# A change to a kernel

A Trainium2 kernel in raw Bass. Each change is traced through the code before it is run; then its result is given, and at the end why.

## The inputs

From the reference program:

~~~python
D_MODEL = 1024
BATCH = 1
SEQ = 512
DEPTH = 2
DEC_BATCH = 1
DEC_SEQ = 256
PAST_LEN = 128
N_MIXERS = 2
N_A = (DEPTH + 1) // 2
N_B = DEPTH // 2
CHUNK = 64
EPS = 1e-6
MLSTM_HEADS = 4
MLSTM_QK = D_MODEL // 2
MLSTM_V = D_MODEL
MLSTM_DK = MLSTM_QK // MLSTM_HEADS
MLSTM_DV = MLSTM_V // MLSTM_HEADS
MLSTM_IN = 2 * MLSTM_QK + 2 * MLSTM_V + 4 * MLSTM_HEADS
M_INIT = -1e30
GLA_HEADS = 4
GLA_K = D_MODEL // 2
GLA_V = D_MODEL
GLA_DK = GLA_K // GLA_HEADS
GLA_DV = GLA_V // GLA_HEADS
GLA_RANK = 16
GLA_TAU = 16.0
GLA_IN = 2 * GLA_K + 2 * GLA_V + 2 * GLA_RANK
D_FF = ((8 * D_MODEL // 3 + 255) // 256) * 256
kernel_name = "bidir_mlstm_gla_hybrid_encoder"
_drawn_inputs = setup_inputs
def setup_inputs(seed: int = 0) -> dict:
    key = jax.random.key(seed)
    ks = jax.random.split(key, 20)
    f32 = jnp.float32
    nrm = lambda k, s, sc: jax.random.normal(k, s, f32) * sc
    gate_offset = jnp.repeat(jnp.array([0.0, 3.0, 0.0, 3.0], f32), MLSTM_HEADS)
    return {
        "x_prompt": nrm(ks[0], (BATCH, SEQ, D_MODEL), 1.0),
        "x_sample": nrm(ks[1], (DEC_BATCH, DEC_SEQ, D_MODEL), 1.0),
        "norm_mix_g": 1.0 + nrm(ks[2], (DEPTH, D_MODEL), 0.02),
        "norm_ffn_g": 1.0 + nrm(ks[3], (DEPTH, D_MODEL), 0.02),
        "norm_final_g": 1.0 + nrm(ks[4], (D_MODEL,), 0.02),
        "mlstm_w_in": nrm(ks[5], (N_A, D_MODEL, MLSTM_IN), D_MODEL ** -0.5),
        "mlstm_b_gate": gate_offset + nrm(ks[6], (N_A, 4 * MLSTM_HEADS), 0.1),
        "mlstm_head_g": 1.0 + nrm(ks[7], (N_A, MLSTM_V), 0.02),
        "mlstm_w_out": nrm(ks[8], (N_A, MLSTM_V, D_MODEL), MLSTM_V ** -0.5),
        "gla_w_in": nrm(ks[9], (N_B, D_MODEL, GLA_IN), D_MODEL ** -0.5),
        "gla_w_a2": nrm(ks[10], (N_B, 2, GLA_RANK, GLA_K), GLA_RANK ** -0.5),
        "gla_b_a": nrm(ks[11], (N_B, 2, GLA_K), 0.1),
        "gla_head_g": 1.0 + nrm(ks[12], (N_B, GLA_V), 0.02),
        "gla_w_out": nrm(ks[13], (N_B, GLA_V, D_MODEL), GLA_V ** -0.5),
        "ffn_w_gu": nrm(ks[14], (DEPTH, D_MODEL, 2 * D_FF), D_MODEL ** -0.5),
        "ffn_w_down": nrm(ks[15], (DEPTH, D_FF, D_MODEL), D_FF ** -0.5),
    }
def setup_inputs(seed=0):
    import zlib
    import numpy as np
    out = dict(_drawn_inputs(seed))
    spreads = {}
    factors = {'norm_ffn_g': 2.774,
     'norm_final_g': 2.872,
     'mlstm_head_g': 3.997,
     'gla_b_a': 2.954,
     'gla_head_g': 6.312}
    for name, (base, spread) in spreads.items():
        noise = np.random.default_rng([zlib.crc32(name.encode()), seed]).standard_normal(out[name].shape)
        drawn = base * np.exp(spread * noise) if base else spread * noise
        out[name] = __import__('jax').numpy.asarray(drawn.astype(out[name].dtype))
    for name, factor in factors.items():
        out[name] = (out[name] * factor).astype(out[name].dtype)
    return out
~~~

## The kernel

This version passes the check below. Parts that the changes do not touch are left out, as marked.

~~~python
from contextlib import ExitStack
import concourse.bass as bass
from concourse import mybir
F32 = mybir.dt.float32
F32R = mybir.dt.float32r
ALU = mybir.AluOpType
ACT = mybir.ActivationFunctionType
P = 128
SEQS = (512, 256)
T = sum(SEQS)
HT = T // 2
TT = T // P
D = 1024
KC = D // P
# ... lines 15 to 19 left out
W = 256
EPS = 1e-6
M_INIT = -1e30
# ... lines 23 to 29 stand in the diff
PDN = tuple(p + nb // 2 for p, nb in zip(PGU, BLOCKS))
# ... lines 31 to 36 stand in the diff
X_ACT = (4, 5)
X_TAKEN = {i: n + 1 for n, i in enumerate(i for i in range(2 * KC) if i not in X_ACT)}
NORM_S = (0, 32, 48, 80)
Y_S = (16, 64)
FIRST_T = (0, 0, 0, 0, 4, 4)
LAST_T = (3, 3, 3, 3, 5, 5)
# ... lines 43 to 45 left out
GATE_BANK = 4
# ... lines 47 to 60 left out
def offsets():
    out, at = {}, [0, 0]
# ... lines 63 to 69 left out
def build(nc, x_prompt, x_sample, norm_mix_g, norm_ffn_g, norm_final_g,
# ... lines 71 to 77 left out
    with ExitStack() as ctx:
# ... lines 79 to 99 left out
        raw, w_hi, w_lo = zip(slot_0, slot_1)
# ... lines 101 to 104 left out
        ht = sb("ht", [P, 4, HT])
# ... lines 106 to 113 left out
        sq_sum = sb("sq_sum", [P, 2, HT])
# ... lines 115 to 139 left out
        h_hi = sb("h_hi", [P, KC, T], F32R)
        h_lo = sb("h_lo", [P, KC, T], F32R)
# ... lines 142 to 149 left out
        HR = -(-HV // 4) * 4
        with ExitStack() as r:
            xs = sb("xs", [P, TT, D], F32, r)
        with ExitStack() as r:
            y_parts = sb("y_parts", [P, NH, HR], F32R, r)
        qkv = sb("qkv", [P, NH, HR])
        with ExitStack() as r:
# ... lines 157 to 164 left out
            with ExitStack() as r2:
                sg = sb("sg", [P, 4, HT], F32, r2)
                at = sb("at", [P, 4, HT], F32, r2)
                w_a2_raw = sb("w_a2_raw", [96, 2, QK], F32, r2)
        o_gate = sb("o_gate", [P, KC, T])
        bank = [ctx.enter_context(nc.psum_tensor(f"bank{i}", [P, 512], F32)) for i in range(8)]
        halves = [slice(0, HT), slice(HT, T)]
# ... lines 172 to 189 left out
        def h_chunk(c, half):
            return qkv[:, c // 2, (2 + c % 2) * T:(3 + c % 2) * T][:, halves[half]]
        def t_parts(n):
            def row(r):
                return y_parts[:, r, 0:2 * T].rearrange("p (a t) -> p a t", a=4)
# ... lines 195 to 201 stand in the diff
        x_loaded = [sem(f"x_loaded{t}") for t in range(TT)]
        vec_loaded, bias_loaded, a2_loaded = sem("vec_loaded"), sem("bias_loaded"), sem("a2_loaded")
        gate_w_loaded = sem("gate_w_loaded")
# ... lines 205 to 210 left out
        w_hi_ready, w_lo_ready = sem("w_hi_ready"), sem("w_lo_ready")
        mm_done = [sem(f"mm_done{s}") for s in range(2)]
        taken = [sem(f"taken{s}") for s in range(2)]
# ... lines 214 to 216 left out
        sq_mul, sq_acc = sem("sq_mul"), sem("sq_acc")
        ss_done, ln_done, rstd_done = sem("ss_done"), sem("ln_done"), sem("rstd_done")
        ht_ready, hi_ready, lo_ready = sem("ht_ready"), sem("hi_ready"), sem("lo_ready")
# ... lines 220 to 224 left out
        a_hi_done, a_ready = sem("a_hi_done"), sem("a_ready")
# ... lines 226 to 242 left out
        op_sum, op_hi, op_lo, p_done = sem("op_sum"), sem("op_hi"), sem("op_lo"), sem("p_done")
        p_copied, c_read, s_act, at_done = sem("p_copied"), sem("c_read"), sem("s_act"), sem("at_done")
        group_sq, t_sum, t_hi, t_lo = sem("group_sq"), sem("t_sum"), sem("t_hi"), sem("t_lo")
# ... lines 246 to 248 left out
        def _(sp):
            def load_x(t):
                src = x_prompt[0, t * P:(t + 1) * P, :] if t < 4 else x_sample[0, (t - 4) * P:(t - 3) * P, :]
# ... lines 252 to 341 left out
        def _(pe):
            def mm(out, lhsT, rhs, start, stop):
                return nc.tensor.matmul(out, lhsT, rhs, start=start, stop=stop)
            def side_by_side(groups, parts, half, kdim, before=None, k_from=0, k_end=True):
# ... lines 346 to 355 left out
                        last = mm(out, wl(k), r0, False, end)
                        if end:
                            lasts.append(last)
# ... lines 359 to 365 stand in the diff
            def of_tile(s, g):
                cs = slice(g % 2 * P, (g % 2 + 1) * P)
                return bank[4 * s + g][:, 0:HT], lambda k: w_hi[s][:, k, cs], lambda k: w_lo[s][:, k, cs]
            def tile_group(s, g, parts, kdim, before=None):
                last, = side_by_side([of_tile(s, g)], parts, g // 2, kdim, before)
                last.then_inc(mm_done[s], 1)
            def tile_seq(q, s, parts, kdim, before=(None,) * 4, hook=None):
                hook = hook or {}
                tile_begin(q, s)
                for g in range(4):
                    tile_group(s, g, parts, kdim, before[g])
                    if g in hook:
                        hook[g]()
            def sum_squares(e, half):
                pe.wait_ge(sq_acc, 16 * e - 2 + 2 * half)
# ... lines 381 to 385 left out
            def fast_tile(q, s, sp, L=None):
# ... lines 387 to 398 left out
                pe.wait_ge(taken[s], 4 * q)
                pe.wait_ge(op_lo, 6 * u + 1)
                product(0, 0, *h_parts(0, 0)).then_inc(p_done, 1)
                if L is not None:
                    pe.wait_ge(t_lo, 4 * L + 1)
                pe.wait_ge(op_lo, 6 * u + 2)
                product(1, 1, *t_parts(2)).then_inc(p_done, 1)
                if L is not None:
                    pe.wait_ge(t_lo, 4 * L + 2)
                pe.wait_ge(op_lo, 6 * u + 3)
                product(2, 2, *t_parts(3)).then_inc(p_done, 1)
# ... lines 410 to 421 stand in the diff
                pe.wait_ge(c_read, 6 * u + 2)
                product(6, 2, *h_parts(1, 1)).then_inc(mm_done[s], 4)
# ... lines 424 to 721 left out
            for L in range(2):
# ... lines 723 to 811 left out
                def first_sum(q, e):
                    pe.wait_ge(taken[0], 4 * (q + 1))
                    sum_squares(e, 0)
                tile_seq(q + 1, 0, y_of, KC)
                tile_seq(q + 1, 1, y_of, KC, hook={2: lambda: first_sum(q + 1, e + 1)})
                for b, nb in enumerate(BLOCKS):
                    n_pairs = nb // 2
                    start = 0
                    if b == 0:
                        q = q0 + PGU[0]
                        for half in range(2):
                            for s in range(2):
                                if half == 0:
                                    tile_begin(q, s)
                                gs = (2 * half, 2 * half + 1)
                                if s == 0:
                                    for last in side_by_side([of_tile(0, g) for g in gs], h_of, half, KC,
# ... lines 829 to 863 stand in the diff
                    pe.wait_ge(last_sq, 1)
                for t in range(3 * half, 3 * half + 3):
                    ts = slice((t - 3 * half) * P, (t - 3 * half + 1) * P)
                    out = bank[0 if half == 0 else 5][:, t:t + 1]
                    last = mm(out, sq_sum[:, half, ts], ones[:, 0:1], True, half == 0)
# ... lines 869 to 871 left out
            pe.wait_ge(taken[0], 8 * PAIRS)
            token_sums(0)
            for n in range(2 * TT):
                t, hf = divmod(n, 2)
                pe.wait_ge(fin_scaled, 12 + t // 3 * 2 + 2 if hf else 12)
                if n == 3:
                    pe.wait_ge(taken[1], 8 * PAIRS)
# ... lines 879 to 886 left out
        def _(act):
            def split(q, s, wait=True, nb=KC):
                act.wait_ge(raw_loaded[s], 16 * (q + 1))
                if wait:
                    act.wait_ge(mm_done[s], 4 * q)
                nc.scalar.copy(w_hi[s][:, 0:nb, :], raw[s][:, 0:nb, :]).then_inc(w_hi_ready, 1)
# ... lines 893 to 897 left out
            def take_gate(L, u):
                h, g = divmod(u, 4)
                src = take(PAIRS * L + PO + h // 2, h % 2, g, GATE_BANK)
# ... lines 901 to 906 left out
            def high(s, out, src=None):
                act.wait_ge(ht_ready, s + 1)
                nc.scalar.copy(out, ht[:, s % 4, :] if src is None else src).then_inc(hi_ready, 1)
            def fast_high(q, s, u, j, after_plain=False):
                if j == 0:
                    act.wait_ge(raw_loaded[s], 16 * (q + 1))
                if after_plain:
                    act.wait_ge(mm_done[j // 4], 4 * q)
                elif j < 6:
                    act.wait_ge(p_done, 6 * (u - 1) + j + 1)
                else:
                    act.wait_ge(mm_done[1 - s], 4 * q + 4 * s)
                if j == 1:
                    act.wait_ge(op_sum, 4 * u + 3)
# ... lines 921 to 927 stand in the diff
                    plain = nb is not None and s == 1
                    if u:
                        act.wait_ge(c_read, 6 * u - 3)
                    act.wait_ge(p_done, 6 * u + 1)
                    nc.scalar.copy(u_tmp[:, 0, :], bank[4 * s][:, 0:HT]).then_inc(p_copied, 1)
                    if not plain:
                        fast_high(nq, ns, u + 1, 0)
                        fast_high(nq, ns, u + 1, 1)
                        fast_high(nq, ns, u + 1, 2)
# ... lines 937 to 961 stand in the diff
                act.wait_ge(t_sum, 4 * L + (4 if n == 4 else 3))
# ... lines 963 to 983 stand in the diff
                act.wait_ge(ss_done, 2 * e + half + 1)
                nc.scalar.activation(rstd[:, half, :], bank[3 * half if e else 7][:, 0:HT], ACT.Ln,
# ... lines 986 to 988 left out
            def norm_high(e, half, chunks=range(KC)):
                for c in chunks:
                    high(NORM_S[e] + 8 * half + c, h_hi[:, c, halves[half]],
                         h_chunk(c, half) if e % 2 else None)
            def squares(q, e, ns):
                for n in ns:
                    i, s, g = n // 8, n // 4 % 2, n % 4
                    c = 4 * i + 2 * s + g % 2
                    act.wait_ge(taken[s], 4 * (q + i) + g + 1)
                    src = xT[:, c, halves[g // 2]]
                    if c == 0:
# ... lines 1000 to 1014 stand in the diff
            def y_high(L, h, g):
                high(Y_S[L] + 4 * h + g, y_hi[2 * h + g % 2][:, halves[g // 2]])
            def take(q, s, g, b=None):
                act.wait_ge(mm_done[s], 4 * q + (g + 1))
                return bank[4 * s + g if b is None else b][:, 0:HT]
# ... lines 1020 to 1240 left out
            for L in range(2):
                q0 = PAIRS * L
                for kind in range(2):
                    q = q0 + kind
                    for s in range(2):
                        for g in range(4):
                            h = 2 * s + g % 2
                            src = take(q, s, g)
# ... lines 1249 to 1290 left out
                split(q0 + POUT + 1, 1)
                split(q0 + PGU[0], 0)
                norm(2 * L + 1, q0 + PGU[0])
                for b, nb in enumerate(BLOCKS):
                    n_pairs = nb // 2
# ... lines 1296 to 1302 stand in the diff
                        src = gate_raw[:, :, :].rearrange("p k (b r) -> p k b r", b=1)
                        dst = g_hi[:, :, :].rearrange("p k (b r) -> p k b r", b=4)[:, :, 0:3, :]
                        nc.scalar.copy(dst, src.to_broadcast([P, KC, 3, 2 * RANK])).then_inc(gw_hi, 1)
                    if L == 0 and b == 1:
                        act.wait_ge(a2_loaded, 16 * 6)
                        act.wait_ge(gw_lo, 3)
                        nc.scalar.copy(w_a2[:, :, :], w_a2_raw[:, :, :]).then_inc(a2_split, 1)
# ... lines 1310 to 1316 stand in the diff
                        log_exp_table()
                        squares(q, 2 * L + 2, range(0, 4))
                        split(q + 1, 0, nb=nb)
                        squares(q, 2 * L + 2, range(4, 8))
# ... lines 1321 to 1345 left out
        def _(dve):
            V = nc.vector
            def split(q, s, nb=KC):
                dve.wait_ge(w_hi_ready, 2 * q + s + 1)
                V.tensor_tensor(w_lo[s][:, 0:nb, :], raw[s][:, 0:nb, :], w_hi[s][:, 0:nb, :].bitcast(F32),
                                ALU.subtract).then_inc(w_lo_ready, 1)
# ... lines 1352 to 1358 left out
            def fast_sums(q, s, u, e=None):
                if e is not None:
                    dve.wait_ge(ss_done, 2 * e + 2)
                dve.wait_ge(raw_loaded[s], 16 * (q + 1))
                if u:
                    dve.wait_ge(op_lo, 6 * u - 3)
                    dve.wait_ge(op_sum, 4 * u)
                V.tensor_tensor(s_tmp[:, 0, :, :], w_block(s, 0, 0), w_block(s, 1, 0), ALU.subtract).then_inc(op_sum, 1)
                dve.wait_ge(op_sum, 4 * u + 1)
                V.tensor_tensor(w_block(s, 1, 0), w_block(s, 1, 0), w_block(s, 1, 1), ALU.add).then_inc(op_sum, 1)
                dve.wait_ge(op_sum, 4 * u + 2)
                V.tensor_tensor(s_tmp[:, 1, :, :], w_block(s, 1, 0), w_block(s, 0, 0), ALU.subtract).then_inc(op_sum, 1)
            def fast_low(q, s, u, j):
                if j < 6:
                    dve.wait_ge(op_hi, 6 * u + j + 1)
                else:
                    dve.wait_ge(w_hi_ready, 2 * q + s + 1)
                V.tensor_tensor(unit(w_lo, j), w_source(s, j), unit(w_hi, j).bitcast(F32), ALU.subtract
                                ).then_inc(op_lo if j < 6 else w_lo_ready, 1)
                if j == 0:
                    dve.wait_ge(op_sum, 4 * u + 3)
# ... lines 1380 to 1386 stand in the diff
                    plain = nb is not None and s == 1
                    dst = at if s else sg
                    p1, v, u1, u2 = u_tmp[:, 0, :], u_tmp[:, 1, :], rstd[:, 0, :], rstd[:, 1, :]
                    out = [bank[4 * s + b][:, 0:HT] for b in range(4)]
                    def times(n, g):
                        dve.wait_ge(s_act, 4 * sp + n)
                        V.tensor_tensor(at[:, g, :], at[:, g, :], sg[:, g, :], ALU.mult).then_inc(at_done, 1)
# ... lines 1394 to 1396 left out
                    dve.wait_ge(p_done, 6 * u + 2)
                    dve.wait_ge(p_copied, u + 1)
                    if u:
                        dve.wait_ge(taken[1 - s], 4 * q + 4 * s)
                    V.tensor_tensor(u1, p1, out[1], ALU.add).then_inc(c_read, 1)
                    if not plain:
                        fast_low(nq, ns, u + 1, 1)
                    dve.wait_ge(p_done, 6 * u + 3)
                    dve.wait_ge(c_read, 6 * u + 1)
                    V.tensor_tensor(u2, u1, out[2], ALU.add).then_inc(c_read, 1)
                    if not plain:
                        fast_low(nq, ns, u + 1, 2)
                    dve.wait_ge(p_done, 6 * u + 4)
                    if s == 0:
                        dve.wait_ge(taken[1], 4 * q)
                        if sp:
                            dve.wait_ge(at_done, 4 * sp)
                    else:
                        dve.wait_ge(a_ready, 4 * f + 4)
                    V.tensor_tensor(dst[:, 0, :], p1, out[3], ALU.add).then_inc(c_read, 1)
                    if not plain:
                        fast_low(nq, ns, u + 1, 3)
# ... lines 1419 to 1424 stand in the diff
                    V.tensor_tensor(dst[:, 3, :], u2, out[0], ALU.add).then_inc(c_read, 1)
                    if not plain:
                        fast_low(nq, ns, u + 1, 4)
# ... lines 1428 to 1435 stand in the diff
                        fast_low(nq, ns, u + 1, 5)
# ... lines 1437 to 1442 stand in the diff
                    if not plain:
                        fast_low(nq, ns, u + 1, 6)
                    if s == 1:
# ... lines 1446 to 1451 stand in the diff
                hi, lo = [p.rearrange("p (h c) t -> p h c t", h=2) for p in t_parts(n)]
                V.tensor_tensor(lo, t_source(n), hi.bitcast(F32), ALU.subtract).then_inc(t_lo, 1)
            def first_pair(L, q, f, e):
                def times(g):
                    dve.wait_ge(mm_done[1], 4 * q + (g + 1))
# ... lines 1457 to 1486 stand in the diff
                    s = NORM_S[e] + 8 * half + c
                    if e % 2:
                        V.scalar_tensor_tensor(out=h_chunk(c, half), in0=xT[:, c, halves[half]],
                                               scalar=gain[e][:, c:c + 1], in1=rstd[:, half, :], op0=ALU.mult,
                                               op1=ALU.mult).then_inc(ht_ready, 1)
                        continue
                    ring(s)
                    V.scalar_tensor_tensor(out=ht[:, s % 4, :], in0=xT[:, c, halves[half]], scalar=gain[e][:, c:c + 1],
                                           in1=rstd[:, half, :], op0=ALU.mult, op1=ALU.mult).then_inc(ht_ready, 1)
            def add_residual(q, s, g, c):
                dve.wait_ge(mm_done[s], 4 * q + (g + 1))
                dve.wait_ge(taken[s], 4 * q + g)
                hs = halves[g // 2]
                if isinstance(c, int):
                    x, src = xT[:, c, hs], bank[4 * s + g][:, 0:HT]
                else:
                    x = xT[:, bass.ds(c, 1), hs]
                    src = bank[4 * s + g][:, 0:HT].rearrange("p (a n) -> p a n", a=1)
                V.tensor_tensor(x, x, src, ALU.add).then_inc(taken[s], 1)
# ... lines 1506 to 1514 left out
            def mlstm():
                row = (lambda d, h: 32 * d + h)
                def weights(h, k, piece):
# ... lines 1518 to 1522 left out
                    first = FIRST_T[j] * P
                    src = bank[j][:, t0 - first:t0 - first + w] if j < 4 else \
# ... lines 1525 to 1783 left out
            for L in range(2):
# ... lines 1785 to 1851 left out
                def last_pair(q, c, e, back=False):
                    if back:
# ... lines 1854 to 1870 stand in the diff
                                        ALU.mult).then_inc(fin_scaled, 1)
                    for g in range(4):
                        add_residual(q, 0, g, 4 + g % 2)
                    dve.wait_ge(taken[0], 4 * q + 4)
                    for half in range(2):
                        for c in range(6):
                            scaled(c, half)
                    for g in range(4):
# ... lines 1879 to 1885 stand in the diff
                        add_residual(q, 0, g, c + g % 2)
# ... lines 1887 to 1895 stand in the diff
                        add_residual(q, 1, g, c + (2 + g % 2))
# ... lines 1897 to 1904 stand in the diff
                    n_pairs = nb // 2
                    f0 = FFP * L + sum(BLOCKS[:b]) // 2
# ... lines 1907 to 1913 stand in the diff
                        hi = g_hi[:, :, :].rearrange("p k (b r) -> p k b r", b=4)[:, :, 0:3, :]
                        lo = g_lo[:, :, :].rearrange("p k (b r) -> p k b r", b=4)[:, :, 0:3, :]
                        V.tensor_tensor(lo, src.to_broadcast([P, KC, 3, 2 * RANK]), hi.bitcast(F32), ALU.subtract
                                        ).then_inc(gw_lo, 1)
                    if L == 0 and b == 1:
# ... lines 1919 to 1927 stand in the diff
                        else:
                            final_pair(q0 + PDN[b] + 1)
# ... lines 1930 to 1942 left out
        def _(pool):
            G = nc.gpsimd
            sq_steps = [1]
            def square(src, first, half, n):
# ... lines 1947 to 1949 left out
                pool.wait_ge(sq_acc, n)
                G.tensor_tensor(sq_new[:, :], src, src, ALU.mult).then_inc(sq_mul, 1)
                sq_steps[0] += 1
                pool.wait_ge(sq_mul, sq_steps[0])
                G.tensor_tensor(sq_sum[:, half, :], sq_sum[:, half, :], sq_new[:, :], ALU.add).then_inc(sq_acc, 1)
            def low(s, out, hi, src=None):
                pool.wait_ge(hi_ready, s + 1)
                G.tensor_tensor(out, ht[:, s % 4, :] if src is None else src, hi.bitcast(F32), ALU.subtract).then_inc(lo_ready, 1)
            def norm_low(e, half, chunks=range(KC)):
                for c in chunks:
                    low(NORM_S[e] + 8 * half + c, h_lo[:, c, halves[half]], h_hi[:, c, halves[half]],
                        h_chunk(c, half) if e % 2 else None)
            def y_low(L, h, g):
# ... lines 1963 to 1985 stand in the diff
                G.affine_select(out=ap, in_=ap, pattern=pat, compare_op=ALU.is_ge, fill=0.0, base=0,
                                channel_multiplier=-sign).then_inc(done, 1)
# ... lines 1988 to 2037 left out
            G.memset(gate_bias[:, :], 0.0).then_inc(consts, 1)
            G.memset(den[:, :], 0.0).then_inc(a_ready, 4)
            G.memset(g_cols[:, :], 0.0)
            G.memset(g_hi[:, :, :].bitcast(mybir.dt.uint32), 0)
            G.memset(g_lo[:, :, :].bitcast(mybir.dt.uint32), 0).then_inc(gw_zero, 1)
            pool.wait_ge(lo_ready, 1)
            norm_low(0, 0, range(1, KC))
            norm_low(0, 1)
            for L in range(2):
                q0 = PAIRS * L
                (gla if L else mlstm)()
                squares(q0 + POUT, 2 * L + 1)
# ... lines 2050 to 2068 stand in the diff
                        G.memset(w_a2_raw[:, :, :], 0.0).then_inc(a2_zero, 1)
                squares(q0 + PDN[-1], 2 * L + 2)
_INS = ["x_prompt", "x_sample", "norm_mix_g", "norm_ffn_g", "norm_final_g", "mlstm_w_in", "mlstm_b_gate",
# ... lines 2072 to 2089 left out
~~~

## The check

Each version is built for the chip and then run in the instruction-level simulator with its race detector on. The run must end, and the outputs must be finite and agree with the reference within bounds. A version can fail by a data race, a semaphore race, a deadlock, NaN or inf, wrong values, a read of memory that it has not written, or a refusal by the build. The simulator fills memory that was never written with NaN and refuses most reads of bytes that still belong to an earlier tile. The race detector takes semaphore waits and drains, with what follows from them, as order. Queue order serves between TensorE's matmuls and transposes, except in the row-tile case below; on another engine it does not order a compute instruction's write after an earlier compute instruction's read, whatever the distance. It also counts as data races, when nothing orders them, two engines on one PSUM bank and 32-partition quadrant, reads included; two matmuls from different row tiles of one tiling mode into one bank and quadrant; and two Pool instructions in which different Q7 cores both read or both write the same 16 partitions, the cores being counted from each operand's start partition. A wait on an engine's compute instruction covers its earlier compute instructions. Most reads of SBUF or PSUM bytes last written under another tensor's name are refused, padding included.

## Change 1, to the kernel above

~~~diff
--- before.py
+++ after.py
@@ -23,7 +23,7 @@
 GLA_TAU = 16.0
 RANK = 16
 PIVOT = P // 2 - 1
-BLOCKS = (4, 2, 4, 4, 4, 4)
+BLOCKS = (2, 4, 4, 4, 4, 4)
 PAIRS = 8 + sum(BLOCKS) // 2 + 2 * len(BLOCKS)
 PQ, PK, PVAL, PO, POUT = 0, 1, 2, 4, 6
 PGU = tuple(8 + sum(BLOCKS[:b]) // 2 + 2 * b for b in range(len(BLOCKS)))
@@ -31,6 +31,7 @@
 FFP = sum(BLOCKS) // 2
 FAST = tuple(sum(BLOCKS[:b]) // 2 - 1 for b in range(len(BLOCKS)))
 ORDER = (0, 3, 1, 2)
+GROUP_SQ = (0, 0, 1, 15, 16)
 SEEN = tuple(ORDER.index(g) + 1 for g in range(4))
 X_BANK = (2, 3, 5, 6, 0, 1, 3, 2, 5, 6, 3, 2, 5, 6, 3, 2)
 X_REUSE = {6: 1, 7: 0, 8: 2, 9: 3, 10: 6, 11: 7, 12: 8, 13: 9, 14: 10, 15: 11}
@@ -195,7 +196,9 @@
             return ((row(0), row(1)), (row(2), row(3)),
                     (t3_hi[:, :, :], t3_lo[:, :, :]),
                     (h_hi[:, 0:4, halves[1]], h_lo[:, 0:4, halves[1]]))[n - 1]
-        def a_part(part, k):
+        def a_part(part, k, b):
+            if b == 0:
+                return y_parts[:, part, k * T:(k + 1) * T]
             return y_parts[:, 2 * (k // 2) + part, (2 + k % 2) * T:(3 + k % 2) * T]
         def t_source(n):
             return (h_block(0, 0), h_block(1, 1), h_block(0, 1), h_block(1, 0))[n - 1]
@@ -359,7 +362,8 @@
                 return lasts
             h_of = (lambda k: h_hi[:, k, :]), (lambda k: h_lo[:, k, :])
             y_of = (lambda k: y_hi[k]), (lambda k: y_lo[k])
-            a_of = (lambda k: a_part(0, k)), (lambda k: a_part(1, k))
+            def a_of(b):
+                return (lambda k: a_part(0, k, b)), (lambda k: a_part(1, k, b))
             def tile_begin(q, s):
                 pe.wait_ge(w_lo_ready, 2 * q + s + 1)
                 pe.wait_ge(taken[s], 4 * q)
@@ -410,12 +414,10 @@
                 pe.wait_ge(op_lo, 6 * u + 4)
                 product(3, 3, *h_parts(1, 0)).then_inc(p_done, 1)
                 if L is not None:
-                    pe.wait_ge(t_lo, 4 * L + 3)
+                    pe.wait_ge(t_lo, 4 * L + 4)
                 pe.wait_ge(op_lo, 6 * u + 5)
                 pe.wait_ge(c_read, 6 * u + 1)
                 product(4, 0, *t_parts(1)).then_inc(p_done, 1)
-                if L is not None:
-                    pe.wait_ge(t_lo, 4 * L + 4)
                 pe.wait_ge(op_lo, 6 * u + 6)
                 product(5, 1, *t_parts(4)).then_inc(p_done, 1)
                 pe.wait_ge(w_lo_ready, 2 * q + s + 1)
@@ -829,35 +831,38 @@
                                                              parts_of(e + 1, half)):
                                         last.then_inc(mm_done[0], 1)
                                 else:
-                                    tile_group(1, gs[0], h_of, KC)
                                     if half == 0:
                                         sum_squares(e + 1, 1)
+                                    tile_group(1, gs[0], h_of, KC)
                                     tile_group(1, gs[1], h_of, KC)
+                        start = 1
+                    if b == 1:
                         for s in range(2):
-                            fast_tile(q + 1, s, 10 * L, L)
-                        start = 2
+                            fast_tile(q0 + PGU[1], s, 10 * L, L)
+                        start = 1
                     for i in range(start, n_pairs):
                         for s in range(2):
                             fast_tile(i + q0 + PGU[b], s, i + (10 * L + FAST[b]))
                     f0 = 4 * (FFP * L + sum(BLOCKS[:b]) // 2) + 4
                     def a_before(half):
                         def before(k):
-                            pe.wait_ge(a_ready, f0 + 4 * (k // 2) + SEEN[2 * half + k % 2])
+                            g = 2 * half + k % 2
+                            pe.wait_ge(a_ready, f0 + 4 * (k // 2) + (SEEN[g] if b else g + 1))
                         return before
                     q = q0 + PDN[b]
                     if b + 1 < len(BLOCKS):
                         with pe.Fori(0, 2) as i:
                             pe.wait_ge(a_ready, f0 + 4 * n_pairs - 3)
-                            tile_seq(i + q, 0, a_of, nb, (a_before(0), None, a_before(1), None))
-                            tile_seq(i + q, 1, a_of, nb)
+                            tile_seq(i + q, 0, a_of(b), nb, (a_before(0), None, a_before(1), None))
+                            tile_seq(i + q, 1, a_of(b), nb)
                     else:
-                        tile_seq(q, 0, a_of, nb, (a_before(0), None, a_before(1), None))
-                        tile_seq(q, 1, a_of, nb)
-                        tile_seq(q + 1, 0, a_of, nb)
+                        tile_seq(q, 0, a_of(b), nb, (a_before(0), None, a_before(1), None))
+                        tile_seq(q, 1, a_of(b), nb)
+                        tile_seq(q + 1, 0, a_of(b), nb)
                         if L == 0:
-                            tile_seq(q + 1, 1, a_of, nb, hook={2: lambda: first_sum(q + 1, e + 2)})
+                            tile_seq(q + 1, 1, a_of(b), nb, hook={2: lambda: first_sum(q + 1, e + 2)})
                         else:
-                            tile_seq(q + 1, 1, a_of, nb)
+                            tile_seq(q + 1, 1, a_of(b), nb)
             def token_sums(half):
                 pe.wait_ge(sq_acc, 62 + half)
                 if half == 1:
@@ -921,7 +926,10 @@
                 if j == 6:
                     act.wait_ge(op_sum, 4 * u + 4)
                 nc.scalar.copy(unit(w_hi, j), w_source(s, j)).then_inc(op_hi if j < 6 else w_hi_ready, 1)
-            def fast_pair(q, sp, nb):
+            def a_high(g, done, at_least, b, i):
+                act.wait_ge(done, at_least)
+                nc.scalar.copy(a_part(0, 2 * i + g % 2, b)[:, halves[g // 2]], at[:, g, :]).then_inc(a_hi_done, 1)
+            def fast_pair(q, sp, nb, b, i):
                 for s in range(2):
                     u = 2 * sp + s
                     nq, ns = (q, 1) if s == 0 else (q + 1, 0)
@@ -937,25 +945,34 @@
                     if s == 0:
                         act.wait_ge(c_read, 6 * u + 3)
                         nc.scalar.activation(sg[:, 0, :], sg[:, 0, :], ACT.Silu).then_inc(s_act, 1)
-                    if not plain:
+                    else:
+                        a_high(0, at_done, 4 * sp + 1, b, i)
+                    if plain:
+                        act.wait_ge(p_done, 6 * u + 2)
+                        split(q + 1, 0, nb=nb)
+                    else:
                         fast_high(nq, ns, u + 1, 3)
                         fast_high(nq, ns, u + 1, 4)
                     if s == 0:
                         act.wait_ge(c_read, 6 * u + 5)
                         nc.scalar.activation(sg[:, 3, :], sg[:, 3, :], ACT.Silu).then_inc(s_act, 1)
+                    else:
+                        a_high(3, at_done, 4 * sp + 2, b, i)
                     if not plain:
                         fast_high(nq, ns, u + 1, 5)
                     if s == 0:
                         act.wait_ge(c_read, 6 * u + 6)
                         nc.scalar.activation(sg[:, 1, :], sg[:, 1, :], ACT.Silu).then_inc(s_act, 1)
+                    else:
+                        a_high(1, at_done, 4 * sp + 3, b, i)
                     if not plain:
                         fast_high(nq, ns, u + 1, 6)
                     if s == 0:
                         act.wait_ge(taken[0], 4 * q + 4)
                         nc.scalar.activation(sg[:, 2, :], sg[:, 2, :], ACT.Silu).then_inc(s_act, 1)
+                    else:
+                        a_high(2, at_done, 4 * sp + 4, b, i)
                     if plain:
-                        act.wait_ge(p_done, 6 * u + 2)
-                        split(q + 1, 0, nb=nb)
                         act.wait_ge(p_done, 6 * u + 6)
                         split(q + 1, 1, nb=nb)
             def t_high(L, n):
@@ -963,21 +980,30 @@
                 dst = t_parts(n)[0].rearrange("p (h c) t -> p h c t", h=2)
                 nc.scalar.copy(dst, t_source(n)).then_inc(t_hi, 1)
             def first_pair(L, q):
-                u = 20 * L
-                for g in range(4):
+                def gate(g):
                     act.wait_ge(taken[1], 4 * q + (g - 3))
                     src = take(q, 0, g)
                     nc.scalar.activation(sg[:, g, :], src, ACT.Silu).then_inc(taken[0], 1)
-                    if g == 1:
-                        for n in (2, 3, 1):
-                            t_high(L, n)
+                gate(0)
+                gate(1)
+                for g in range(2):
+                    a_high(g, taken[1], 4 * q + g + 1, 0, 0)
+                gate(2)
+                gate(3)
+                split(q + 1, 0, nb=BLOCKS[0])
+                t_high(L, 2)
+                t_high(L, 3)
+                for g in range(2, 4):
+                    a_high(g, taken[1], 4 * q + g + 1, 0, 0)
+                split(q + 1, 1, nb=BLOCKS[0])
+                t_high(L, 4)
+            def first_operands(L, q):
+                u = 20 * L
                 for j in range(5):
-                    fast_high(q + 1, 0, u, j, True)
-                act.wait_ge(mm_done[0], 4 * q + 4)
-                act.wait_ge(mm_done[1], 4 * q + 4)
-                t_high(L, 4)
-                fast_high(q + 1, 0, u, 5, True)
-                fast_high(q + 1, 0, u, 6, True)
+                    fast_high(q, 0, u, j, True)
+                t_high(L, 1)
+                fast_high(q, 0, u, 5, True)
+                fast_high(q, 0, u, 6, True)
             def log_exp_table():
                 nc.scalar.preload_act_table_set("natural_log_exp_and_others")
             def norm_rstd(e, half):
@@ -1000,15 +1026,15 @@
                         act.wait_ge(ss_done, 2 * (e - 1) + g // 2 + 1)
                         nc.scalar.activation(sq_sum[:, g // 2, :], src, ACT.Square).then_inc(sq_acc, 1)
                         continue
-                    if n >= 5:
+                    if n >= 5 and e % 2 == 0:
                         act.wait_ge(sq_acc, 16 * (e - 1) + max(n - 3, 3))
                     nc.scalar.activation(sg[:, n % 4, :], src, ACT.Square).then_inc(group_sq, 1)
             def norm(e, q):
                 log_exp_table()
                 norm_rstd(e, 0)
-                norm_high(e, 0)
-                if e == 2:
-                    squares(q - 2, 2, (15,))
+                norm_high(e, 0, range(4))
+                squares(q - 2, e, (15,))
+                norm_high(e, 0, range(4, KC))
                 split(q, 1)
                 norm_rstd(e, 1)
                 norm_high(e, 1)
@@ -1296,7 +1322,8 @@
                     if b == 0:
                         first_pair(L, q0 + PGU[0])
                     for i in range(1 if b == 0 else 0, n_pairs):
-                        fast_pair(i + q0 + PGU[b], i + 10 * L + FAST[b], nb if i == n_pairs - 1 else None)
+                        fast_pair(i + q0 + PGU[b], i + 10 * L + FAST[b], nb if i == n_pairs - 1 else None,
+                                  b, i)
                     if L == 0 and b == 0:
                         act.wait_ge(gate_w_loaded, 32)
                         act.wait_ge(gw_zero, 2)
@@ -1310,7 +1337,9 @@
                     if b + 1 < len(BLOCKS):
                         for s in range(2):
                             split(q0 + PDN[b] + 1, s, nb=nb)
-                        for j in range(7):
+                        if b == 0:
+                            first_operands(L, q0 + PGU[1])
+                        for j in range(7 if b else 0):
                             fast_high(q0 + PGU[b + 1], 0, 2 * (10 * L + FAST[b + 1]), j, True)
                     else:
                         q = q0 + PDN[b]
@@ -1380,7 +1409,12 @@
                     dve.wait_ge(op_lo, 6 * u + 1)
                     V.tensor_tensor(w_block(s, 0, 0), w_block(s, 0, 1), s_tmp[:, 1, :, :], ALU.subtract
                                     ).then_inc(op_sum, 1)
-            def fast_pair(q, sp, f, nb):
+            def a_low(f, n, g, b, i):
+                dve.wait_ge(a_hi_done, 4 * f + n)
+                dve.wait_ge(a_ready, 4 * f + n + 3)
+                hi, lo = [a_part(part, 2 * i + g % 2, b)[:, halves[g // 2]] for part in range(2)]
+                V.tensor_tensor(lo, at[:, g, :], hi.bitcast(F32), ALU.subtract).then_inc(a_ready, 1)
+            def fast_pair(q, sp, f, nb, b, i):
                 for s in range(2):
                     u = 2 * sp + s
                     nq, ns = (q, 1) if s == 0 else (q + 1, 0)
@@ -1419,6 +1453,8 @@
                     if s == 1:
                         dve.wait_ge(c_read, 6 * u + 3)
                         times(1, 0)
+                    if plain:
+                        split(q + 1, 0, nb)
                     dve.wait_ge(p_done, 6 * u + 5)
                     dve.wait_ge(c_read, 6 * u + 2)
                     V.tensor_tensor(v, u1, out[0], ALU.add).then_inc(c_read, 1)
@@ -1428,8 +1464,6 @@
                     if s == 1:
                         dve.wait_ge(c_read, 6 * u + 5)
                         times(2, 3)
-                    if plain:
-                        split(q + 1, 0, nb)
                     dve.wait_ge(p_done, 6 * u + 6)
                     V.tensor_tensor(dst[:, 1, :], u2, out[1], ALU.subtract).then_inc(c_read, 1)
                     if not plain:
@@ -1437,6 +1471,8 @@
                     if s == 1:
                         dve.wait_ge(c_read, 6 * u + 6)
                         times(3, 1)
+                    if plain:
+                        a_low(f, 3, 1, b, i)
                     dve.wait_ge(mm_done[s], 4 * q + 4)
                     dve.wait_ge(c_read, 6 * u + 4)
                     V.tensor_tensor(dst[:, 2, :], v, out[2], ALU.add).then_inc(taken[s], 4)
@@ -1446,6 +1482,7 @@
                         dve.wait_ge(taken[1], 4 * q + 4)
                         times(4, 2)
                     if plain:
+                        a_low(f, 4, 2, b, i)
                         split(q + 1, 1, nb)
             def t_low(L, n, i):
                 dve.wait_ge(t_hi, 4 * L + i)
@@ -1457,30 +1494,38 @@
                     dve.wait_ge(taken[0], 4 * q + (g + 1))
                     dve.wait_ge(a_ready, 4 * f + 4)
                     V.tensor_tensor(at[:, g, :], sg[:, g, :], bank[4 + g][:, 0:HT], ALU.mult).then_inc(taken[1], 1)
-                u = 20 * L
                 times(0)
+                times(1)
                 dve.wait_ge(lo_ready, NORM_S[e] + 16)
                 b11, b12, b21, b22 = h_block(0, 0), h_block(0, 1), h_block(1, 0), h_block(1, 1)
                 V.tensor_tensor(b11, b12, b11, ALU.subtract).then_inc(t_sum, 1)
                 dve.wait_ge(t_sum, 4 * L + 1)
                 V.tensor_tensor(b12, b22, b12, ALU.subtract).then_inc(t_sum, 1)
-                times(1)
                 dve.wait_ge(t_sum, 4 * L + 2)
                 V.tensor_tensor(b22, b22, b11, ALU.subtract).then_inc(t_sum, 1)
                 dve.wait_ge(t_sum, 4 * L + 3)
                 V.tensor_tensor(b21, b22, b21, ALU.subtract).then_inc(t_sum, 1)
+                split(q + 1, 0, BLOCKS[0])
                 t_low(L, 2, 1)
+                times(2)
                 t_low(L, 3, 2)
-                t_low(L, 1, 3)
-                fast_sums(q + 1, 0, u, e)
-                times(2)
-                for j in range(4):
-                    fast_low(q + 1, 0, u, j)
                 times(3)
-                fast_low(q + 1, 0, u, 4)
-                t_low(L, 4, 4)
-                fast_low(q + 1, 0, u, 5)
-                fast_low(q + 1, 0, u, 6)
+                a_low(f, 3, 2, 0, 0)
+                a_low(f, 4, 3, 0, 0)
+                split(q + 1, 1, BLOCKS[0])
+            def norm_second(e):
+                def low(c):
+                    s = NORM_S[e] + KC + c
+                    dve.wait_ge(hi_ready, s + 1)
+                    dve.wait_ge(lo_ready, s)
+                    src = h_chunk(c, 1) if e % 2 else ht[:, s % 4, :]
+                    V.tensor_tensor(h_lo[:, c, halves[1]], src, h_hi[:, c, halves[1]].bitcast(F32), ALU.subtract
+                                    ).then_inc(lo_ready, 1)
+                for c in range(KC):
+                    norm_half(e, 1, (c,))
+                    if c:
+                        low(c - 1)
+                low(KC - 1)
             def norm_half(e, half, chunks=range(KC)):
                 dve.wait_ge(rstd_done, 2 * e + half + 1)
                 for c in chunks:
@@ -1854,17 +1899,26 @@
                         dve.wait_ge(x_back[2], 16 * (L + 1))
                     for g in range(4):
                         add_residual(q, 0, g, c + g % 2)
-                    split(q + 1, 0)
                     if back:
                         dve.wait_ge(x_back[3], 16 * (L + 1))
-                    for g in range(3):
-                        add_residual(q, 1, g, c + 2 + g % 2)
-                    norm_half(e, 0)
+                    add_residual(q, 1, 0, c + 2)
+                    dve.wait_ge(w_hi_ready, 2 * (q + 1) + 1)
+                    V.tensor_tensor(w_lo[0][:, 0:4, :], raw[0][:, 0:4, :], w_hi[0][:, 0:4, :].bitcast(F32),
+                                    ALU.subtract)
+                    add_residual(q, 1, 1, c + 3)
+                    V.tensor_tensor(w_lo[0][:, 4:8, :], raw[0][:, 4:8, :], w_hi[0][:, 4:8, :].bitcast(F32),
+                                    ALU.subtract).then_inc(w_lo_ready, 1)
+                    add_residual(q, 1, 2, c + 2)
+                    norm_half(e, 0, range(4))
                     add_residual(q, 1, 3, c + 3)
+                    norm_half(e, 0, range(4, KC))
+                    dve.wait_ge(group_sq, GROUP_SQ[e + 1])
+                    dve.wait_ge(sq_acc, 16 * e - 1)
+                    V.tensor_tensor(sq_sum[:, 1, :], sq_sum[:, 1, :], sg[:, 3, :], ALU.add).then_inc(sq_acc, 1)
                     split(q + 1, 1)
                     if e == 2:
                         gates_taken(1, 0)
-                    norm_half(e, 1)
+                    norm_second(e)
                 def final_pair(q):
                     def scaled(c, half):
                         V.tensor_scalar(y_fin[:, c, halves[half]], xT[:, c, halves[half]], gain[4][:, c:c + 1], None,
@@ -1879,7 +1933,7 @@
                         add_residual(q, 1, g, 6 + g % 2)
                         dve.wait_ge(taken[1], 4 * q + g + 1)
                         scaled(6 + g % 2, g // 2)
-                def pair(q, c, back=False, fast=None, nb=KC):
+                def pair(q, c, back=False, fast=None, nb=KC, first=None):
                     if back:
                         dve.wait_ge(x_back[0], 16 * (L + 1))
                     for g in range(4):
@@ -1887,9 +1941,9 @@
                     if fast is None:
                         split(q + 1, 0, nb)
                     else:
-                        fast_sums(q + 1, 0, fast)
-                        for j in range(4):
-                            fast_low(q + 1, 0, fast, j)
+                        fast_sums(q + 1, 0, fast, None if first is None else 2 * L + 1)
+                        fast_low(q + 1, 0, fast, 0)
+                        fast_low(q + 1, 0, fast, 1)
                     if back:
                         dve.wait_ge(x_back[1], 16 * (L + 1))
                     for g in range(4):
@@ -1897,8 +1951,12 @@
                     if fast is None:
                         split(q + 1, 1, nb)
                     else:
-                        for j in range(4, 7):
+                        for j in range(2, 7):
                             fast_low(q + 1, 0, fast, j)
+                            if first == 1 and j == 4:
+                                t_low(L, 1, 4)
+                    if first == 4:
+                        t_low(L, 4, 3)
                 pair(q0 + POUT, 0, True)
                 last_pair(q0 + POUT + 1, 4, 2 * L + 1, True)
                 for b, nb in enumerate(BLOCKS):
@@ -1907,7 +1965,7 @@
                     if b == 0:
                         first_pair(L, q0 + PGU[0], f0, 2 * L + 1)
                     for i in range(1 if b == 0 else 0, n_pairs):
-                        fast_pair(i + q0 + PGU[b], i + 10 * L + FAST[b], i + f0, nb if i == n_pairs - 1 else None)
+                        fast_pair(i + q0 + PGU[b], i + 10 * L + FAST[b], i + f0, nb if i == n_pairs - 1 else None, b, i)
                     if L == 0 and b == 0:
                         dve.wait_ge(gw_hi, 3)
                         src = gate_raw[:, :, :].rearrange("p k (b r) -> p k b r", b=1)
@@ -1919,9 +1977,9 @@
                         dve.wait_ge(a2_split, 1)
                         w = w_a2[32:64, :, :]
                         V.tensor_tensor(w, w_a2_raw[32:64, :, :], w.bitcast(F32), ALU.subtract).then_inc(a2_split, 1)
-                    pair(q0 + PDN[b], 0, nb=nb)
+                    pair(q0 + PDN[b], 0, nb=nb, first=None if b else 4)
                     if b + 1 < len(BLOCKS):
-                        pair(q0 + PDN[b] + 1, 4, fast=2 * (10 * L + FAST[b + 1]))
+                        pair(q0 + PDN[b] + 1, 4, fast=2 * (10 * L + FAST[b + 1]), first=None if b else 1)
                     else:
                         if L == 0:
                             last_pair(q0 + PDN[b] + 1, 4, 2)
@@ -1963,23 +2021,21 @@
                 c, hs = 2 * h + g % 2, halves[g // 2]
                 low(Y_S[L] + 4 * h + g, y_lo[c][:, hs], y_hi[c][:, hs])
             def squares(q, e):
-                for n in range(16 if e < 4 else 15):
+                for n in range(15):
                     i, s, g = n // 8, n // 4 % 2, n % 4
                     c = 4 * i + 2 * s + g % 2
-                    if n == 15:
-                        norm_low(e, 0)
                     if c == 0 and e % 2:
                         pool.wait_ge(ss_done, 2 * (e - 1) + g // 2 + 1)
                     pool.wait_ge(taken[s], 4 * (q + i) + g + 1)
                     if e % 2:
                         square(xT[:, c, halves[g // 2]], c == 0, g // 2, 16 * (e - 1) + n)
                     elif c:
-                        pool.wait_ge(group_sq, 14 * (e // 2 - 1) + max(1, n - 1))
+                        pool.wait_ge(group_sq, GROUP_SQ[e] + max(1, n - 1))
                         pool.wait_ge(sq_acc, 16 * (e - 1) + n)
                         G.tensor_tensor(sq_sum[:, g // 2, :], sq_sum[:, g // 2, :], sg[:, n % 4, :], ALU.add
                                         ).then_inc(sq_acc, 1)
                 if e < 4:
-                    norm_low(e, 1)
+                    norm_low(e, 0)
             def causal(ap, d, tiles, done):
                 sign = 1 if d == 0 else -1
                 pat = [[sign, P]] if tiles == 1 else [[0, tiles], [sign, P]]
@@ -2050,19 +2106,13 @@
                 for b, nb in enumerate(BLOCKS):
                     f0 = FFP * L + sum(BLOCKS[:b]) // 2
                     def activated(f, n, i, g):
-                        hi, lo = [a_part(part, 2 * i + g % 2)[:, halves[g // 2]] for part in range(2)]
-                        G.tensor_copy(hi, at[:, g, :]).then_inc(a_hi_done, 1)
+                        hi, lo = [a_part(part, 2 * i + g % 2, b)[:, halves[g // 2]] for part in range(2)]
                         pool.wait_ge(a_hi_done, 4 * f + n)
                         G.tensor_tensor(lo, at[:, g, :], hi.bitcast(F32), ALU.subtract).then_inc(a_ready, 1)
-                    if b == 0:
-                        pool.wait_ge(t_lo, 4 * L + 3)
-                        for g in range(4):
-                            pool.wait_ge(taken[1], 4 * (q0 + PGU[0]) + (g + 1))
-                            activated(f0, g + 1, 0, g)
-                    for i in range(1 if b == 0 else 0, nb // 2):
-                        for n, g in enumerate(ORDER):
-                            pool.wait_ge(at_done, 4 * (i + 10 * L + FAST[b]) + (n + 1))
-                            activated(i + f0, n + 1, i, g)
+                    for i in range(nb // 2):
+                        for n, g in enumerate(ORDER if b else range(4)):
+                            if n < 2 or i < nb // 2 - 1:
+                                activated(i + f0, n + 1, i, g)
                     if L == 0 and b == 0:
                         G.memset(g_hi[:, :, :].bitcast(mybir.dt.uint32), 0)
                         G.memset(g_lo[:, :, :].bitcast(mybir.dt.uint32), 0).then_inc(gw_zero, 1)
~~~

### Trace

1. Hunks in order.
- `BLOCKS` becomes (2,4,4,4,4,4): PGU=(8,11,15,…), PDN=(9,13,…), FAST=(-1,0,2,4,6,8); PAIRS stays 31.
- New `GROUP_SQ` (0,0,1,15,16).
- `a_part` gains `b`; block 0 sits at `y_parts[:, part, k*T:(k+1)*T]`. `a_of(b)` follows.
- `fast_tile`: product 4 waits `t_lo` 4L+4; the later wait goes.
- PE: `sum_squares(e + 1, 1)` moves earlier; the first fast tile moves to b==1; `a_before` uses g+1 for b==0.
- ACT: `a_high` writes the hi parts (`a_hi_done`); plain `split` moves up; `first_pair` reordered; `first_operands`; `squares` and `norm` run n=15 for every e.
- DVE: `a_low` (`a_ready`), `first_pair`, `norm_second` (`lo_ready`), `last_pair` (split in two, `sq_acc` add), `pair(first=)`.
- Pool: `squares` stops at n=14, `norm_low(e, 0)` last; `activated` keeps only the subtraction.

2. `a_ready`, block 0, L=0, f0=0. The memset gives 4. Pool does g=0,1 (5, 6); DVE `a_low(f,3,2)` waits `a_ready` 4f+n+3=6, gives 7; the next waits 7, gives 8. Can Pool's next increment (f=1, n=1) slip in? It waits `a_hi_done` 5, behind `at_done` 1, behind DVE's `times(1, 0)`, and the write of `at[:, 0]` before that waits `a_ready` 4f+4=8. The order 5,6,7,8,9 is fixed. In a plain pair, f=2: Pool 13, 14; DVE waits 14 and 15. PE's g+1 and SEEN match these orders.

3. Does `a_high` overwrite parts PE still reads? Block 2's first `a_high` waits `at_done`, behind `p_done` of a fast tile PE issues after block 1's down matmuls; a wait on a later PE instruction covers them. For block 0, rows 0,1, columns [0,2T): earlier readers include the POUT matmuls on y parts, covered through `taken[1]` 4q+g+1, whose `times` waits `mm_done[1]` of pair PGU[0].

4. Rows 0,1 [0,2T) are also `t_parts(1)`. `t_high(L, 1)` follows `fast_high(q, 0, u, j, True)` with q=11: j=0..3 wait `mm_done[0]` 44, j=4 waits `mm_done[1]` 44. All block-0 down matmuls (pairs 9, 10) are complete. The earlier lo writes were waited on by PE through `a_ready`. `t_low(L, 1, 4)` waits `t_hi` 4, the ACT order being 2,3,4,1; the DVE order of `t_lo` is 2,3,4,1, so product 4's wait of 4L+4 covers T1 and T4. Next layer's writes come far later.

5. `t_high(L, 4)` writes `h_hi[:, 0:4, halves[1]]`, read by pair 8's g=2,3 matmuls. It follows `split(q + 1, 1)`, which waits `mm_done[1]` 36; `gate(3)` waited `mm_done[0]` 36. `t_low(L, 4, 3)` waits on it. Closed by those two waits.

6. `first_pair` cycle? PE half 0 (slots 0,1), then half 1. ACT: gate(0,1), `a_high` g=0,1 on `taken[1]` 33, 34, gates 2,3, split on `mm_done[0]` 36. DVE `split(q + 1, 0)` waits `w_hi_ready` 19, needing gate(3), which waits `taken[1]` 32 and `mm_done[0]` 36. `t_high(L, 2)` needs `t_sum` 3, issued before. `times(2)` follows `t_low(L, 2, 1)`, and ACT reaches `a_high(2)` after both t_highs. No cycle. `t_high(L, 2)` writes row(2); `t3_hi` is declared in left-out lines.

7. `lo_ready`: Pool gives half 0 (NORM_S+1..8), DVE half 1, `low(c)` waiting `lo_ready` s=NORM_S+8+c. Each DVE increment follows the previous count. For e=2 `ring(s)` is left out; ht slot s%4 for c=0..3 needs lo of half-0 chunks from Pool, which depend only on ACT's `norm_high(e, 0)`. For e=0 Pool keeps `norm_low(0, 1)`; whether the left-out DVE code for e=0 still calls `norm_half` is not printed.

8. `sq_acc` and `group_sq`. Odd e: Pool's 15 squares give 16(e-1)+15; DVE waits 16e-1, gives 16e. ACT adds one `group_sq` for e=1; e=2 adds 14 (n=0,2 have c==0): totals 1, 15, 16, as in `GROUP_SQ`. DVE waits `GROUP_SQ[e + 1]`: 1, 15, 16. `sum_squares(e, 1)` waits 16e. Counts agree. Next writer of `sg[:, 3]`, gate(3), waits `mm_done[0]` of g=3, issued after `sum_squares(e + 1, 1)`'s wait.

9. `last_pair` cycle? ACT `squares(…, (15,))` waits `taken[1]` 4(q+1)+4, which DVE gives after `norm_half(e, 0, range(4))`. For e=2, `norm_half(range(4, KC))` follows it. ACT then runs chunks 4..7 and `split(q, 1)`. PE `sum_squares` half 1 needs DVE's add only. No cycle. The e odd write of `sg[:, 3]` has no `sq_acc` wait; earlier readers of `sg` include `times` in the previous layer's FFN and aliased mixer tensors (`with ExitStack() as r`), ordered via `taken[1]` from DVE and via the POUT matmuls. Some of the aliasing tensors are left out.

10. The split `w_lo[0]` write: the first half has no increment, the second increments `w_lo_ready`, covering the earlier. It waits `w_hi_ready` 2(q+1)+1, whose ACT split waited `mm_done[0]`. The second half comes behind the same wait.

11. Plain `split(q + 1, 0)` moved up on ACT, s=1, u odd. It writes `w_hi[0][:, 0:nb]` after `mm_done[0]` 4(q+1) and `p_done` 6u+2. The same two waits stood before, so only the position differs; in the old place it also followed nothing on DVE for s=1. `unit` is left out, so which units occupy rows 0:4 of slot 0 cannot be formed; the 6u+2 wait implies units 0,1. DVE read those units in `fast_low`, covered through `op_lo` and `p_done`. DVE's split now precedes `p_done` 6u+5 and waits `w_hi_ready`; ACT reaches it after `a_high(0)` on `at_done` 4sp+1, which `times(1, 0)` issues just before. It needs `raw_loaded[0]` of q+1; the SP waits are left out.

12. WAR on `at` against ACT's new read: DVE's next write of `at` waits `a_ready` 4f+4, each lo having waited `a_hi_done`. Pool's four increments in a non-plain pair are in its queue. Closed by that wait.

13. `first_operands` timing. ACT j=1 waits `op_sum` 4u+3 from `fast_sums`, which DVE issues after slot-0 residuals of pair 10. DVE does `fast_low` 0,1, slot-1 residuals, then 2..6; ACT j=4 waits only PE. `t_low(L, 1, 4)` after j=4 needs `t_high(L, 1)`, next on ACT. `first == 4` sits after `split(q + 1, 1)` of pair 9. `fast_sums` overwrites `raw[0]` blocks after `raw_loaded`; `s_tmp` waits `ss_done` 2e+2. With L=1, u=20, the `if u` waits are met by layer 0.

14. PE `Fori` for b=0: `a_ready` f0+4n_pairs-3 = 5; nb=2, k=0,1 wait 5, 6, then 7, 8. SP's loading depends on `BLOCKS` in left-out lines, including when `raw[s]` is refilled for pair 9 and pair 11; those waits cannot be checked.

15. Weighing. No printed line gives a certain fault: counts on `a_ready`, `t_lo`, `lo_ready`, `sq_acc`, `group_sq` agree and no cycle forms. Residual risk lies in the aliased `sg` write and the SP waits. The riskiest new access is `t_high(L, 1)` over block 0's a parts, closed by `act.wait_ge(mm_done[j // 4], 4 * q)` at j=4. The version is expected to pass.

Verdict before the run: it passes the check (chance of passing: 62 in 100).

### Result

The version deadlocked.

~~~text
DeadlockException: Deadlock detected!
simulate(): machine quiescent with 48 timeline(s) still parked — deadlock:
  core 0 I-11843: parked on SemWait { wait: SyncWait { sync_type: semaphore, id: 208, ant_name: Some("at_done"), wait_mode: sem_ge_imm, wait_value: Some(1), wait_reg: None }, receive_overhead_ns: 8 }
  core 0 I-14921: parked on SemWait { wait: SyncWait { sync_type: semaphore, id: 202, ant_name: Some("op_hi"), wait_mode: sem_ge_imm, wait_value: Some(16), wait_reg: None }, receive_overhead_ns: 7 }
  core 0 I-18493: parked on SemWait { wait: SyncWait { sync_type: semaphore, id: 154, ant_name: Some("a_hi_done"), wait_mode: sem_ge_imm, wait_value: Some(5), wait_reg: None }, receive_overhead_ns: 35 }
[cut]
~~~

## Trying a fix

The first three waits shown, before the message is cut, all belong to block 1's first `fast_pair` at L=0, sp=0, s=1, u=1. ACT waits at `a_high(0, at_done, 4 * sp + 1, b, i)`, `at_done` 1. DVE waits in `fast_low(nq, ns, u + 1, 3)`, `op_hi` 6*2+3+1=16. Pool waits for `a_hi_done` 4*1+1=5. DVE issues `times(1, 0)`, the source of `at_done` 1, only after that `fast_low`; ACT issues `fast_high(nq, ns, u + 1, 3)`, the source of `op_hi` 16, only after the added `a_high(0, ...)`: a cycle. ACT must issue operand 3 first. Moving DVE's `fast_low` would also serve, but would delay a PE operand. The three later `a_high` calls already follow operands 4, 5 and 6.

~~~diff
--- before.py
+++ after.py
@@ -946,5 +946,7 @@
                         act.wait_ge(c_read, 6 * u + 3)
                         nc.scalar.activation(sg[:, 0, :], sg[:, 0, :], ACT.Silu).then_inc(s_act, 1)
-                    else:
+                    if not plain:
+                        fast_high(nq, ns, u + 1, 3)
+                    if s == 1:
                         a_high(0, at_done, 4 * sp + 1, b, i)
                     if plain:
@@ -952,5 +954,4 @@
                         split(q + 1, 0, nb=nb)
                     else:
-                        fast_high(nq, ns, u + 1, 3)
                         fast_high(nq, ns, u + 1, 4)
                     if s == 0:
~~~

Operand 3 waits only `p_done` 6u+4, so `op_hi` 16 arrives, DVE reaches `times(1, 0)`, and `at_done` 1 frees ACT and then Pool. No count changes, and each semaphore's increments keep their order. Plain pairs keep their order. The remaining risk is a second fault hidden behind the early stop: the unseen SP refills, the aliased `sg` write, or layer 1's norm. Those weigh moderately against an otherwise certain cure. Chance of passing: 77 in 100.

The patched version passed the check.

The pass confirms that the cycle is gone and that the forecast's feared second fault does not show in the simulator; the patched version was not run on a chip. The patch cures the fault, since operand 3 no longer stands behind `at_done`. It gives up only the place of `a_high(0, ...)` ahead of that operand and keeps the change. Moving `fast_low(nq, ns, u + 1, 3)` behind `times(1, 0)` was not tested.

## Why change 1 failed

An engine's stream is in order, so a wait blocks all that follows it there; a wait can be met only if none of what its producer needs comes later in the waiting engine's own stream. In the kernel before the change Pool waited on `at_done` and made the hi copy, so ScalarE's `fast_pair` held no such wait, and no operand copy stood behind one. A chip would hang too (not run): the Trainium skill's "Debugging Trainium Hangs" lists unsatisfiable semaphore waits as a cause.

The trace in hindsight. No step tested the non-plain `fast_pair` for a cycle, although four `a_high` waits were added there. Step 11 examined the right line only for the plain case: "ACT reaches it after `a_high(0)` on `at_done` 4sp+1, which `times(1, 0)` issues just before." That holds when `fast_low(nq, ns, u + 1, 3)` is skipped; the non-plain case was left unchecked.

Step 2 followed the chain back to `times(1, 0)` for ordering only, and assumed that it is reached. One more link back stands the `fast_low` in front of it, and both lines are printed.

Step 15's "no cycle forms" is false: steps 6, 9 and 13 looked at `first_pair`, `last_pair` and `first_operands`, not at the fast pairs. Its "No printed line gives a certain fault" is false as well, since both waits of the cycle and their order are printed. Two smaller sentences are false as well, and the failure did not turn on them. Step 11's "in the old place it also followed nothing on DVE for s=1" overlooks `act.wait_ge(c_read, 6 * u - 3)` at the head of that trip. Step 7's "depend only on ACT's `norm_high(e, 0)`" overlooks Pool's own stream, in which `norm_low(e, 0)` stands behind the trips of `squares` and their waits. The deciding counts in steps 1, 2, 8 and 14 recount correctly. The aliased `sg` write and the SP waits, which step 15 named as the residual risk, caused no failure in the patched version.

To carry over. When a wait is added to an engine's stream or moved in it, list what the producing engine waits for before the awaited increment, follow those waits back through the other engines, and check that none of it is issued after the new wait in the waiting engine's own stream. Do this for each branch of a flag such as `plain`, beginning with the first trip.
